# A change to a kernel

A Trainium2 kernel in Tile. Each change is traced through the code before it is run; then its result is given, and at the end why.

## The inputs

From the reference program:

~~~python
D_MODEL = 1024
BATCH = 1
SEQ = 512
DEPTH = 2
DEC_BATCH = 8
DEC_SEQ = 16
PAST_LEN = 512
CHUNK = 64
D_MIX = D_MODEL
D_LRU = D_MIX // 4
LRU_HEADS = 4
LRU_BLOCK = D_LRU // LRU_HEADS
CONV_W = 4
LRU_C = 8.0
D_SSM = D_MIX // 4
SSM_GROUP = 16
SSM_GROUPS = D_SSM // SSM_GROUP
SSM_STATE = 64
HEAD_DIM = 64
N_Q_HEADS = (D_MIX // 2) // HEAD_DIM
N_KV_HEADS = 2
GQA_GROUP = N_Q_HEADS // N_KV_HEADS
D_ATT = N_Q_HEADS * HEAD_DIM
D_KV = N_KV_HEADS * HEAD_DIM
WINDOW = 128
BAND_PREV = WINDOW // CHUNK
ROPE_THETA = 10000.0
D_IN = 2 * D_LRU + D_SSM + D_ATT + 2 * D_KV
D_FF = 4 * D_MODEL
RMS_EPS = 1e-6
NEG_INF = -1e30
kernel_name = "hybrid_rglru_s5_swa_stream_step"
F32 = jnp.float32
~~~

The reference program's inputs, by name, type and shape:

~~~text
x_prompt: float32 [1, 512, 1024]
x_sample: float32 [8, 16, 1024]
cache_conv_a: float32 [2, 8, 3, 256]
state_lru: float32 [2, 8, 256]
state_ssm_re: float32 [2, 8, 16, 64]
state_ssm_im: float32 [2, 8, 16, 64]
cache_k: float32 [2, 8, 128, 2, 64]
cache_v: float32 [2, 8, 128, 2, 64]
norm1: float32 [2, 1024]
w_in: float32 [2, 1024, 1536]
conv_w: float32 [2, 4, 256]
conv_b: float32 [2, 256]
w_rg: float32 [2, 4, 64, 64]
b_rg: float32 [2, 256]
w_ig: float32 [2, 4, 64, 64]
b_ig: float32 [2, 256]
lru_lambda: float32 [2, 256]
ssm_a_re: float32 [2, 16, 64]
ssm_a_im: float32 [2, 16, 64]
ssm_b_re: float32 [2, 16, 64, 16]
ssm_b_im: float32 [2, 16, 64, 16]
ssm_c_re: float32 [2, 16, 16, 64]
ssm_c_im: float32 [2, 16, 16, 64]
ssm_d: float32 [2, 256]
ssm_log_dt: float32 [2, 16]
w_glu: float32 [2, 256, 256]
b_glu: float32 [2, 256]
attn_sinks: float32 [2, 8]
w_out: float32 [2, 1024, 1024]
norm2: float32 [2, 1024]
w_up: float32 [2, 1024, 4096]
w_down: float32 [2, 4096, 1024]
norm_f: float32 [1024]
~~~

## The kernel

This version passes the check below. Parts that the changes do not touch are left out, as marked.

~~~python
import math
from contextlib import ExitStack
import numpy as np
import concourse.bass as bass
import concourse.tile as tile
from concourse import mybir
from concourse._compat import with_exitstack
from concourse.masks import make_identity
F32 = mybir.dt.float32
F32R = mybir.dt.float32r
I32 = mybir.dt.int32
AF = mybir.ActivationFunctionType
OP = mybir.AluOpType
AX = mybir.AxisListType
DM = 1024
NG = 320
DEPTH = 2
PAST = 512
_INS = [
    "x_prompt", "x_sample", "cache_conv_a", "state_lru", "state_ssm_re", "state_ssm_im", "cache_k", "cache_v",
    "norm1", "w_in", "conv_w", "conv_b", "w_rg", "b_rg", "w_ig", "b_ig", "lru_lambda",
    "ssm_a_re", "ssm_a_im", "ssm_b_re", "ssm_b_im", "ssm_c_re", "ssm_c_im", "ssm_d", "ssm_log_dt",
    "w_glu", "b_glu", "attn_sinks", "w_out", "norm2", "w_up", "w_down", "norm_f",
]
_OUTS = [
# ... lines 26 to 28 left out
def _rope_tables():
# ... lines 30 to 32 left out
    for g in range(2):
        pos[g, :256] = 256 * g + np.arange(256)
        pos[g, 256:] = PAST + np.tile(np.arange(16), 4)
# ... lines 36 to 41 left out
def _cols(a):
    a = np.asarray(a)
    return a.reshape(-1, 128).T
_SM = ["norm1", "norm2", "conv_w", "conv_b", "b_rg", "b_ig", "lru_lambda", "ssm_d", "b_glu", "norm_f"]
def _layout(inputs):
    I = {n: np.asarray(inputs[n]) for n in _INS}
    A = {}
# ... lines 49 to 51 left out
    def tiles(w):
        return w.reshape(8, 128, -1, 128).transpose(2, 1, 0, 3)
# ... lines 54 to 57 left out
    A["w_in"] = np.stack([tiles(I["w_in"][l][:, ccol]) for l in range(DEPTH)])
# ... lines 59 to 93 left out
    coll = R["coll"].transpose(0, 3, 2, 1).reshape(2, 36, 256)
# ... lines 95 to 104 left out
class Carve:
    def __init__(self, t):
        self.t = t
    def at(self, off, *shape, parts=128):
        n = 1
        for s in shape:
            n *= s
        v = self.t[0:parts, off:off + n]
        if len(shape) == 2:
            v = v.rearrange("p (a b) -> p a b", b=shape[1])
        elif len(shape) == 3:
            v = v.rearrange("p (a b c) -> p a b c", b=shape[1], c=shape[2])
        elif len(shape) == 4:
            v = v.rearrange("p (a b c d) -> p a b c d", b=shape[1], c=shape[2], d=shape[3])
        return v
@with_exitstack
def encoder_kernel(ctx: ExitStack, tc: tile.TileContext, a, o):
    nc = tc.nc
    PE, V, S, G = nc.tensor, nc.vector, nc.scalar, nc.gpsimd
    mm = PE.matmul
    tt = V.tensor_tensor
    act = S.activation
    def gcopy(out, in_):
        return G.tensor_scalar(out, in_, 1.0, 0.0, OP.mult, OP.add)
    def pool(name, bufs, **kw):
        return ctx.enter_context(tc.tile_pool(name=name, bufs=bufs, **kw))
# ... lines 131 to 133 left out
    tp = pool("tp", 1)
    pm = pool("pm", 1, space=bass.MemoryType.PSUM)
    banks = {"mm": 3, "sm": 4, "fin": 1}
    def bank(tag):
        return pm.tile([128, 512], F32, tag=tag, name=tag, bufs=banks[tag])
    def bank3(tag, b, c):
        return bank(tag)[:, 0:b * c].rearrange("p (b c) -> p b c", c=c)
    def transpose(out, in_):
        n = in_.shape[0]
        PE.transpose(out, in_, ident[0:n, 0:n])
    def bigr():
        return big.tile([128, 8, 2, NG], F32R, tag="big", name="bigr")
    def bigf():
        return big.tile([128, 5192], F32, tag="big", name="bigf")
    ident = cst.tile([128, 128], F32, name="ident")
    make_identity(nc, ident)
    ones = cst.tile([128, 1], F32, name="ones")
    G.memset(ones, 1.0 / DM)
    act(cst.tile([128, 1], F32, name="early"), ones, AF.Exp)
    sgn = cst.tile([128, 1], F32, name="sgn")
    G.memset(sgn[0:64], -1.0)
    G.memset(sgn[64:128], 1.0)
    msg = cst.tile([128, 1], F32, name="msg")
    G.memset(msg[0:64], 1.0)
    G.memset(msg[64:128], -1.0)
    xT = cst.tile([128, 2, 8, NG], F32, name="xT")
    sm = cst.tile([128, a["sm"].shape[1]], F32, name="sm")
# ... lines 161 to 171 left out
    nskp = cst.tile([128, 2, 4], F32, name="nskp")
    nsks = cst.tile([128, 2], F32, name="nsks")
    hcols = cst.tile([128, 12], F32, name="hcols")
    l2sp = cst.tile([128, 2, 4], F32, name="l2sp")
    Mm = cst.tile([128, 8, 4, 16], F32, name="Mm")
    G.memset(Mm, 0.0)
    tab = cst.tile([128, 3840], F32, name="tab")
    setup = [bigf(), 0]
    def stile(parts, *shape):
        n = 1
        for v in shape:
            n *= v
        v = Carve(setup[0]).at(setup[1], *shape, parts=parts)
        setup[1] += n
        return v
    def dma(out, in_):
        return nc.sync.dma_start(out, in_)
    def wload(src, n):
        raw = wp.tile([128, 4, 128], F32, tag="raw", name="raw", bufs=4)
        dma(raw, src[:, 4 * n:4 * n + 4])
        return raw
    def wunit(src, raws=None):
        out = []
        for n in range(2):
            raw = raws[n] if raws else wload(src, n)
            h = wp.tile([128, 4, 128], F32R, tag="wh", name="wh")
            l = wp.tile([128, 4, 128], F32R, tag="wl", name="wl", bufs=4)
            act(h, raw, AF.Copy)
            tt(l, raw, h.bitcast(F32), OP.subtract)
            out.append((h, l))
        return out
    def wfull(src, raws=None):
        if raws:
            return raws
        l = wp.tile([128, 4, 128], F32R, tag="wl", name="wl", bufs=4).bitcast(F32)
        h = wload(src, 0)
        dma(l, src[:, 4:8])
        return h, l
    class Unit:
        def __init__(self, src, prods, norm=None, full=False, raws=None):
            self.src, self.prods, self.norm, self.full, self.raws = src, prods, norm, full, raws
            self.w = self.mid = None
        def load(self):
            if self.w is None:
                self.w = wfull(self.src, self.raws) if self.full else wunit(self.src, self.raws)
        def half(self, pt, m, n):
            for k in range(4 * n, 4 * n + 4):
                if self.full:
                    mm(pt, lhsT=self.w[n][:, k % 4], rhs=m[:, k], start=k == 0, stop=k == 7)
                else:
                    h, l = self.w[n]
                    mm(pt, lhsT=h[:, k % 4], rhs=m[:, k, 0], start=k == 0, stop=False)
                    mm(pt, lhsT=h[:, k % 4], rhs=m[:, k, 1], start=False, stop=False)
                    mm(pt, lhsT=l[:, k % 4], rhs=m[:, k, 0], start=False, stop=k == 7)
    def stream(items):
        items = list(items)
        units = [i for i in items if isinstance(i, Unit)]
        wait, late = [], []
        def clear(all_=False):
            for f in late:
                f()
            late.clear()
            while wait and (wait[0][0].norm is None or wait[0][0].norm.r is not None):
                unit, evac, pt = wait.pop(0)
                more = evac(pt)
                if more is not None:
                    late.append(more)
        for it in items:
            if not isinstance(it, Unit):
                it()
                continue
            it.load()
            n = units.index(it) + 1
            if n < len(units):
                units[n].load()
            for m, evac in it.prods:
                m = m() if callable(m) else m
                pt = bank("mm")[:, 0:NG]
                for half in range(2):
                    it.half(pt, m, half)
                    if half == 0:
                        if it.mid:
                            it.mid()
                            it.mid = None
                        clear()
                    yield
                wait.append((it, evac, pt))
            it.w = None
        clear()
        clear()
        assert not wait
    def run(*gens):
        for g in gens:
            for _ in g:
                pass
    def weave(steps, n, fill, m):
        done = 0
        for i in range(n):
            next(steps, None)
            while done < (i + 1) * m // n:
                next(fill, None)
                done += 1
    class Norm:
        def __init__(self, g, gain, full=False):
            self.g, self.gain, self.full = g, gain, full
            if full:
                self.h = Carve(bigf()).at(0, 8, NG)
            else:
                self.h = bigr() if gain is not None else None
            self.ss = tp.tile([128, NG], F32, tag="ss", name="ss", bufs=1)
            self.todo, self.r = [], None
        def scaled(self, k):
            x = xT[:, self.g, k]
            if self.full:
                V.tensor_scalar(self.h[:, k], x, self.gain(k), None, OP.mult)
            elif self.gain is not None:
                c = self.gain(k)
                act(self.h[:, k, 0], x, AF.Copy, scale=c)
                V.scalar_tensor_tensor(self.h[:, k, 1], x, c, self.h[:, k, 0].bitcast(F32), OP.mult, OP.subtract)
        def square(self, k):
            x = xT[:, self.g, k]
            if k == 0:
                act(self.ss, x, AF.Square)
            else:
                sq = tp.tile([128, NG], F32, tag="sq", name="sq", bufs=1)
                tail = self.gain is None and k > 5
                if tail:
                    tt(sq, x, x, OP.mult)
                else:
                    act(sq, x, AF.Square)
                if k == 7 and tail:
                    self.todo.append((sq, False, True))
                elif k == 7 or tail:
                    V.scalar_tensor_tensor(self.ss, self.ss, 1e-6 * DM / 128, sq, OP.add, OP.add)
                    self.todo.append((self.ss, True, not tail))
                else:
                    G.tensor_tensor(self.ss, self.ss, sq, OP.add)
        def sums(self, v, start, stop):
            if start:
                self.bank = bank("fin")
            for i, t0 in enumerate((0, 128, 192)):
                mm(self.bank[:, 320 + i:321 + i], lhsT=v[:, t0:t0 + 128], rhs=ones, start=start and i == 0, stop=stop and i == 2)
        def flush(self):
            for t in self.todo:
                self.sums(*t)
            self.todo = []
        def add(self, k):
            self.scaled(k)
            self.square(k)
        def rsqrt(self):
            x = self.bank[:, 320:323]
            w = tp.tile([128, 2, 3], F32, tag="rsq", name="rsq", bufs=2)
            wi = tp.tile([128, 3], I32, tag="rsqi", name="rsqi", bufs=2)
# ... lines 325 to 335 left out
        def finish(self):
            with tc.high_priority():
                self.r = self.broadcast(self.rsqrt())
        def broadcast(self, y):
            b = self.bank[:, 0:NG]
            for i, (t0, p0) in enumerate(((0, 0), (128, 0), (256, 64))):
                n = 128 - p0
                mm(b[:, t0:t0 + n], lhsT=y[p0:128, i:i + 1].to_broadcast([n, 128]), rhs=ident[p0:128, p0:128], start=True, stop=True)
            r = tp.tile([128, NG], F32, tag="r", name="r", bufs=2)
            act(r, b, AF.Copy, scale=0.375)
            return r
    def small_prep():
        for n, name in enumerate(("b_rg", "b_ig", "b_glu")):
            V.tensor_scalar(hcols[:, 4 * n:4 * n + 4], cols[:, W[name]:W[name] + 4], 0.5, None, OP.mult)
        V.tensor_scalar(nskp, skp, -1.0, None, OP.mult)
        V.tensor_scalar(nsks, sks, -1.0, None, OP.mult)
# ... lines 352 to 367 left out
    def lru_const():
        lam = cols[:, W["lru_lambda"]:W["lru_lambda"] + 4]
        w = stile(128, 4, 4)
        z, z2, p, mx = (w[:, i] for i in range(4))
        both = stile(128, 2, 36)
        ab, y = both[:, 0, 0:4], both[:, 1, 0:4]
        V.tensor_scalar(mx, lam, -1.0, 0.0, OP.mult, OP.max)
        V.scalar_tensor_tensor(ab, lam, -1.0, lam, OP.mult, OP.min)
        V.tensor_copy(both[:, 0, 4:36], cT[:, 64:96])
        exp_small(both[:, 1], both[:, 0], 36)
        V.tensor_scalar(z, y, 2.0, None, OP.add)
        V.reciprocal(z, z)
        tt(z, z, y, OP.mult)
        tt(z2, z, z, OP.mult)
        V.tensor_scalar(p, z2, 1.0 / 15, 1.0 / 13, OP.mult, OP.add)
        for c in (1.0 / 11, 1.0 / 9, 1.0 / 7, 1.0 / 5, 1.0 / 3, 1.0):
            tt(p, p, z2, OP.mult)
            V.tensor_scalar(p, p, c, None, OP.add)
        tt(p, p, z, OP.mult)
        V.scalar_tensor_tensor(p, p, 2.0, mx, OP.mult, OP.add)
        V.tensor_scalar(l2sp[:, 0], p, -4.0, None, OP.mult)
        V.tensor_scalar(l2sp[:, 1], p, 2.0, None, OP.mult)
        return both[:, 1, 4:36]
    s5s = cst.tile([128, 9, 32], F32, name="s5s")
    AR, AIS, C4, S4, RHO, A4R, A4I, FR, FIS = (s5s[:, i] for i in range(9))
    def s5_small(dt):
        lr, li = cT[:, 0:32], cT[:, 32:64]
        w = stile(128, 13, 32)
        x, mag, th, k, r, ar, c1, sn, ai, den, t1, t2, nr = (w[:, i] for i in range(13))
        tt(x, lr, dt, OP.mult)
        exp_small(mag, x, 32)
        tt(th, li, dt, OP.mult)
        V.tensor_scalar(k, th, 0.15915494309189535, 12582912.0, OP.mult, OP.add)
        V.tensor_scalar(k, k, 12582912.0, None, OP.subtract)
        V.scalar_tensor_tensor(r, k, -6.28125, th, OP.mult, OP.add)
        V.scalar_tensor_tensor(r, k, -1.93500518798828125e-3, r, OP.mult, OP.add)
        V.scalar_tensor_tensor(r, k, -3.0199159819e-7, r, OP.mult, OP.add)
        V.tensor_scalar(r, r, -3.1415925, 3.1415925, OP.max, OP.min)
        act(sn, r, AF.Sin)
        act(ar, r, AF.Abs)
        V.tensor_scalar(ar, ar, -1.0, 1.57079632679, OP.mult, OP.add)
        act(c1, ar, AF.Sin)
        tt(AR, mag, c1, OP.mult)
        tt(ai, mag, sn, OP.mult)
        V.tensor_scalar(AIS, ai, sgn, None, OP.mult)
        tt(den, lr, lr, OP.mult)
        tt(t1, li, li, OP.mult)
        tt(den, den, t1, OP.add)
        V.reciprocal(den, den)
        V.tensor_scalar(nr, AR, -1.0, None, OP.add)
        tt(t1, nr, lr, OP.mult)
        tt(t2, ai, li, OP.mult)
        tt(t1, t1, t2, OP.add)
        tt(FR, t1, den, OP.mult)
        tt(t1, ai, lr, OP.mult)
        tt(t2, nr, li, OP.mult)
        tt(t1, t1, t2, OP.subtract)
        tt(t1, t1, den, OP.mult)
        V.tensor_scalar(FIS, t1, sgn, None, OP.mult)
        for _ in range(2):
            tt(t1, sn, c1, OP.mult)
            tt(t2, sn, sn, OP.mult)
            V.tensor_scalar(c1, t2, -2.0, 1.0, OP.mult, OP.add)
            V.tensor_scalar(sn, t1, 2.0, None, OP.mult)
        V.tensor_copy(C4, c1)
        V.scalar_tensor_tensor(S4, sn, -1.0, sgn.to_broadcast([128, 32]), OP.mult, OP.mult)
        tt(t1, mag, mag, OP.mult)
        tt(RHO, t1, t1, OP.mult)
        tt(A4R, RHO, C4, OP.mult)
        V.scalar_tensor_tensor(A4I, RHO, -1.0, S4, OP.mult, OP.mult)
    def cmul(eng, out, jout, wr, wis, z, jz, tmp, conj=False):
        A, B = (OP.subtract, OP.add) if conj else (OP.add, OP.subtract)
        eng.tensor_tensor(tmp, wis, jz, OP.mult)
        eng.tensor_tensor(out, wr, z, OP.mult)
        eng.tensor_tensor(out, out, tmp, A)
        if jout is not None:
            eng.tensor_tensor(tmp, wis, z, OP.mult)
            eng.tensor_tensor(jout, wr, jz, OP.mult)
            eng.tensor_tensor(jout, jout, tmp, B)
    def s5_const(L, K):
# ... lines 448 to 450 left out
        K["B"] = cst.tile([128, 8, 128], F32, name="Bm")
        K["C"] = cst.tile([128, 16, 4, 16], F32, name="Cm")
# ... lines 453 to 481 left out
        M = K["M"]
# ... lines 483 to 497 left out
        n = 2
        while n < 64:
            h = n // 2
            cm_, sm_ = cos[:, :, n:n + 1], s1[:, :, n:n + 1]
            ch, sh = cos[:, :, h:h + 1], s1[:, :, h:h + 1]
            t1 = tmp[:, :, 0:1]
            e1.tensor_tensor(cm_, ch, ch, OP.mult)
            e1.tensor_tensor(t1, sh, sh, OP.mult)
            e1.tensor_tensor(cm_, cm_, t1, OP.subtract)
            e1.tensor_tensor(sm_, ch, sh, OP.mult)
            e1.tensor_tensor(sm_, sm_, sm_, OP.add)
            m = n - 1
# ... lines 510 to 526 left out
    def layer_small(L, P):
        gg = cst.tile([128, 1024], F32, tag="gg", name="gg")
        dma(gg, a["gg"][L])
        P["bd"] = [gg[:, 256 * n:256 * n + 256].rearrange("p (t c) -> p t c", t=2) for n in range(2)]
        P["wglu"] = gg[:, 512:1024].rearrange("p (k c) -> p k c", k=2)
        P["s0"] = s0v[:, L]
        P["coll"] = cst.tile([128, 2, 36], F32, tag="coll", name="coll")
        P["send"] = cst.tile([128, 144], F32, tag="send", name="send")
        P["S5"] = {}
        yield from s5_const(L, P["S5"])
    def gelu2(eng, out, x):
        w = tp.tile([128, NG], F32, tag="gw", name="gw", bufs=1)
        act(w, x, AF.Square, scale=math.sqrt(0.044715))
        eng.scalar_tensor_tensor(w, w, 1.0, x, OP.add, OP.mult)
        act(w, w, AF.Tanh, scale=0.7978845608028654)
        V.scalar_tensor_tensor(out, w, 1.0, x, OP.add, OP.mult)
    class Proj:
        pass
    def in_alloc(q):
        q.uap = tp.tile([128, 2, 336], F32, tag="uap", name="uap", bufs=1)
        q.ub = tp.tile([128, 2, NG], F32, tag="ub", name="ub", bufs=2)
        q.q = tp.tile([128, 4, 256], F32, tag="q", name="q", bufs=2)
        q.qS = tp.tile([128, 4, 4, 16], F32, tag="qS", name="qS", bufs=2)
        q.ga = tp.tile([128, 2, NG], F32, tag="ga", name="ga", bufs=1)
        q.kS = tp.tile([128, 64], F32, tag="kS", name="kS", bufs=1)
        q.vS = tp.tile([128, 64], F32, tag="vS", name="vS", bufs=1)
    def in_evac(L, P, g, q, kind, i, pt):
        r = q.r
        early = q.early[kind] if kind in q.early else 0
        if kind == "ub" and i < early:
            act(q.ub[:, i], pt, AF.Copy)
            G.tensor_tensor(q.ub[:, i], q.ub[:, i], r, OP.mult)
        elif kind == "ua" and i < early:
            u = q.uap[:, i]
            v = u[:, 259:335].rearrange("p (b t) -> p b t", t=19)[:, :, 3:19]
            act(u[:, 3:259], pt[:, 0:256], AF.Copy)
            act(v, pt[:, 256:320].rearrange("p (b t) -> p b t", t=16), AF.Copy)
            G.tensor_tensor(u[:, 3:259], u[:, 3:259], r[:, 0:256], OP.mult)
            G.tensor_tensor(v, v, r[:, 256:320].rearrange("p (b t) -> p b t", t=16), OP.mult)
        elif kind == "ua":
            u = q.uap[:, i]
            tt(u[:, 3:259], pt[:, 0:256], r[:, 0:256], OP.mult)
            tt(u[:, 259:335].rearrange("p (b t) -> p b t", t=19)[:, :, 3:19],
               pt[:, 256:320].rearrange("p (b t) -> p b t", t=16), r[:, 256:320].rearrange("p (b t) -> p b t", t=16), OP.mult)
        elif kind == "ub":
            tt(q.ub[:, i], pt, r, OP.mult)
        elif kind == "ga":
            t = tp.tile([128, NG], F32, tag="t", name="t", bufs=2)
            tt(t, pt, r, OP.mult)
            gelu2(V, q.ga[:, i], t)
        elif kind == "v":
            vT = tp.tile([128, NG], F32, tag="t", name="t", bufs=2)
            tt(vT, pt, r, OP.mult)
            gcopy(q.vS, vT[:, 256:320])
            def turn():
                b = bank3("sm", 2, 128)
                for j in range(2):
                    transpose(b[:, j], vT[:, 128 * j:128 * j + 128])
                act(kvs[L]["vt"][:, 2 * g:2 * g + 2], b, AF.Copy)
                dma(o["vs"][L, g], q.vS)
                if g == 1:
                    dma(o["vp"][L], kvs[L]["vt"][:, 3])
            return turn
        else:
            sw = tp.tile([128, NG], F32, tag="sw", name="sw", bufs=2)
            for p in range(0, 128, 64):
                act(sw[p:p + 32], pt[p + 32:p + 64], AF.Copy)
                act(sw[p + 32:p + 64], pt[p:p + 32], AF.Copy)
            G.tensor_tensor(sw, sw, q.sinr, OP.mult)
            if kind == "q":
                t = tp.tile([128, NG], F32, tag="t", name="t", bufs=2)
                tt(t, pt, q.cosr, OP.mult)
                tt(q.q[:, i], t[:, 0:256], sw[:, 0:256], OP.add)
                v4 = lambda z: z[:, 256:320].rearrange("p (b t) -> p b t", t=16)
                tt(q.qS[:, :, i], v4(t), v4(sw), OP.add)
            else:
                t = tp.tile([128, NG], F32, tag="t", name="t", bufs=2)
                tt(t, pt, q.cosr, OP.mult)
                tt(kvs[L]["kT"][:, 256 * g:256 * g + 256], t[:, 0:256], sw[:, 0:256], OP.add)
                tt(q.kS, t[:, 256:320], sw[:, 256:320], OP.add)
                dma(o["ks"][L, g], q.kS)
                if g == 1:
                    dma(o["kp"][L], kvs[L]["kT"][:, 384:512])
    kvs = {}
    def in_proj(L, g, norm, q, raws=None):
        w_in = a["w_in"][L]
        units = [("ua", 0), ("ua", 1), ("ub", 0), ("ub", 1), ("k", 0), ("v", 0)]
        units += [("q", i) for i in range(4)] + [("ga", 0), ("ga", 1)]
        def begin():
            if g == 0:
                kvs[L] = {"kT": cst.tile([128, 512], F32, tag="kT", name="kT"), "vt": cst.tile([128, 4, 128], F32, tag="vt", name="vt")}
            in_alloc(q)
            q.early = {"ua": 2, "ub": 2} if L == 0 and g == 0 else {"ua": 2}
        def factors():
            norm.finish()
            q.r = norm.r
            cs = tp.tile([128, 2, NG], F32, tag="cs", name="cs", bufs=1)
            q.cosr, q.sinr = cs[:, 0], cs[:, 1]
            dma(cs, a["rope"][g])
            for t in (q.cosr, q.sinr):
                G.tensor_tensor(t, t, q.r, OP.mult)
        def evac(kind, i):
            def f(pt):
                with tc.high_priority() if norm.full else ExitStack():
                    return in_evac(L, None, g, q, kind, i, pt)
            return f
        items = [Unit(w_in[n], [(lambda: norm.h, evac(kind, i))], norm, norm.full, raws if n == 0 else None)
                 for n, (kind, i) in enumerate(units)]
        items[1].mid, items[2].mid = norm.flush, factors
        return [begin] + items
    def lru(L, P, g, q, mix, c):
        u = q.uap
        LP = 332
        us = u[:, :, 259:335].rearrange("p c (b t) -> p c b t", t=19)
        if g == 0:
            G.memset(u[:, :, 0:3], 0.0)
        else:
            gcopy(u[:, :, 0:3], P["coll"][:, :, 33:36])
        gcopy(us[:, :, :, 0:3], ccT[:, :, 24 * L + 12 * g:24 * L + 12 * g + 12].rearrange("p c (b t) -> p c b t", t=3))
        col = lambda name, n: cols[:, W[name] + n:W[name] + n + 1]
        x2, t2, i2 = (c.at(3200 + 2 * LP * n, 2, LP) for n in range(3))
        for ct in range(2):
            xc, t_, i_ = x2[:, ct], t2[:, ct], i2[:, ct]
            act(xc, u[:, ct, 0:LP], AF.Identity, scale=col("conv_w", 8 * L + ct), bias=col("conv_b", 2 * L + ct))
            for j in range(1, 4):
                V.scalar_tensor_tensor(xc, u[:, ct, j:j + LP], col("conv_w", 8 * L + 2 * j + ct), xc, OP.mult, OP.add)
        for ct in range(2):
            xc, t_, i_ = x2[:, ct], t2[:, ct], i2[:, ct]
            yield
            gcopy(P["coll"][:, ct, 9 + 12 * g:21 + 12 * g].rearrange("p (b t) -> p b t", t=3), us[:, ct, :, 16:19])
            gcopy(P["coll"][:, ct, 33:36], u[:, ct, 256:259])
            for n, dst in enumerate((t_, i_)):
                b = bank("sm")[:, 0:LP]
                mm(b, lhsT=P["bd"][n][:, ct], rhs=xc, start=True, stop=True)
                act(dst, b, AF.Tanh, scale=0.5, bias=hcols[:, 4 * n + 2 * L + ct:4 * n + 2 * L + ct + 1])
            V.scalar_tensor_tensor(i_, i_, 1.0, xc, OP.add, OP.mult)
            a_ = xc
            ns, sp = (l2sp[:, n, 2 * L + ct:2 * L + ct + 1] for n in range(2))
            act(a_, t_, AF.Exp, scale=ns, bias=ns)
            act(t_, t_, AF.Tanh, scale=sp, bias=sp)
        act(t2, t2, AF.Sqrt, scale=0.25)
        V.scalar_tensor_tensor(t2, x2, 1.0, t2, OP.add, OP.mult)
        tt(i2, i2, t2, OP.mult)
        G.memset(x2[:, :, 258:LP:19], 0.0)
        gcopy(i2[:, :, 258:LP:19], ccT[:, :, 48 + 8 * L + 4 * g:48 + 8 * L + 4 * g + 4])
        h = t2
        for ct in range(2):
            init = 0.0 if g == 0 else P["coll"][:, ct, 8:9]
            V.tensor_tensor_scan(h[:, ct], x2[:, ct], i2[:, ct], init, OP.mult, OP.add)
        gcopy(P["coll"][:, :, 8:9], h[:, :, 255:256])
        hs = h[:, :, 256:332].rearrange("p c (b t) -> p c b t", t=19)[:, :, :, 3:19]
        gcopy(P["coll"][:, :, 4 * g:4 * g + 4], hs[:, :, :, 15])
        ov = i2[:, :, 0:NG]
        G.tensor_tensor(ov[:, :, 0:256], h[:, :, 0:256], q.ga[:, :, 0:256], OP.mult)
        G.tensor_tensor(ov[:, :, 256:320].rearrange("p c (b t) -> p c b t", t=16), hs,
                        q.ga[:, :, 256:320].rearrange("p c (b t) -> p c b t", t=16), OP.mult)
        mix = mix()
        act(mix[:, 0:2, 0], ov, AF.Copy, scale=0.5)
        V.scalar_tensor_tensor(mix[:, 0:2, 1], ov, 0.5, mix[:, 0:2, 0].bitcast(F32), OP.mult, OP.subtract)
        if g == 1:
            dma(o["coll"][L], P["coll"])
    def s5(L, P, g, q, mix, c):
        K = P["S5"]
        u = q.ub
        D, J, Us, zz = c.at(0, 16, 80), c.at(1280, 16, 80), c.at(2560, 2, 4, 80), c.at(2560, 2, NG)
        f = lambda t: t.rearrange("p g n -> p (g n)")
        col = lambda name, n: cols[:, W[name] + n:W[name] + n + 1]
        bl, e, je = (tp.tile([128, 16, 5], F32, tag=n, name=n) for n in ("bl", "se", "sj"))
        cts = [(ct, slice(8 * ct, 8 * ct + 8)) for ct in range(2)]
        for ct, gs in cts:
            if ct:
                yield
            u2 = c.at(640 * ct, 8, 4, 16, parts=80)
            b = bank3("sm", 4, 128)[0:80]
            for t in range(4):
                transpose(b[:, t], u[:, ct, t::4])
            act(u2.rearrange("p g t c -> p t g c"), b.rearrange("p t (g c) -> p t g c", c=16), AF.Copy)
        for ct, gs in cts:
            yield
            u2 = c.at(640 * ct, 4, 128, parts=80)
            b = bank3("sm", 4, 80)
            for k in range(4):
                transpose(b[:, k], u2[:, k])
            V.tensor_copy(Us[:, ct], b)
        for ct, gs in cts:
            yield
            d, jz = D[:, gs], J[:, gs]
            bs = [bank3("sm", 4, 80) for r in range(2)]
# ... lines 715 to 728 left out
        for ct, gs in cts:
# ... lines 730 to 740 left out
        for ct, gs in cts:
            yield
            d = D[:, gs]
            y2 = c.at(1280 + 640 * ct, 4, 4, 32, parts=80)
            bs = [bank3("sm", 4, 64)[0:80] for r in range(2)]
            tc2 = lambda t: t.rearrange("p t c -> p (t c)")
            for k in range(4):
                for r, p in enumerate((slice(0, 64), slice(64, 128))):
                    mm(bs[r][:, k], lhsT=Us[p, ct, k], rhs=tc2(K["M"][p, 4 * ct + k]), start=k == 0, stop=False)
            for k in range(4):
                for r in range(2):
                    mm(bs[r][:, k], lhsT=d[:, 2 * k + r], rhs=tc2(K["C"][:, 8 * ct + 2 * k + r]), start=False, stop=k == 3)
            for r, b in enumerate(bs):
                act(y2[:, :, :, 16 * r:16 * r + 16], b.rearrange("p k (t c) -> p t k c", c=16), AF.Copy)
        for ct, gs in cts:
            y2 = c.at(1280 + 640 * ct, 4, 4, 32, parts=80)
            yield
            b = bank3("sm", 4, 80)
            for t in range(4):
                transpose(b[:, t], y2[:, t].rearrange("p k c -> p (k c)"))
            n4 = lambda t: t.rearrange("p (n t) -> p n t", t=4)
            V.scalar_tensor_tensor(n4(zz[:, ct]), n4(u[:, ct]), col("ssm_d", 2 * L + ct), b.rearrange("p t n -> p n t"), OP.mult, OP.add)
            gelu2(V, zz[:, ct], zz[:, ct])
        sl = D[:, :, 63:80:4]
        for h in range(2):
            act(je[64 * h:64 * h + 64], sl[64 - 64 * h:128 - 64 * h], AF.Copy)
        lay = lambda t: t[:, 16 * L:16 * L + 16].unsqueeze(2).to_broadcast([128, 16, 5])
        G.tensor_tensor(e, sl, lay(A4R), OP.mult)
        G.tensor_tensor(je, je, lay(A4I), OP.mult)
        G.tensor_tensor(e, e, je, OP.add)
        G.tensor_tensor(e, e, bl, OP.add)
        gcopy(P["send"][:, 128:144], e[:, :, 0])
        gcopy(P["send"][:, 64 * g:64 * g + 64].rearrange("p (b g) -> p g b", b=4), e[:, :, 1:5])
        sg = c.at(1280, 2, NG)
        yield
        for ct in range(2):
            b = bank("sm")[:, 0:NG]
            for k in range(2):
                mm(b, lhsT=P["wglu"][:, k, 128 * ct:128 * ct + 128], rhs=zz[:, k], start=k == 0, stop=k == 1)
            act(sg[:, ct], b, AF.Tanh, scale=0.25, bias=hcols[:, 8 + 2 * L + ct:9 + 2 * L + ct])
        V.scalar_tensor_tensor(sg, sg, 1.0, zz, OP.add, OP.mult)
        mix = mix()
        act(mix[:, 2:4, 0], sg, AF.Copy, scale=0.25)
        V.scalar_tensor_tensor(mix[:, 2:4, 1], sg, 0.25, mix[:, 2:4, 0].bitcast(F32), OP.mult, OP.subtract)
        if g == 1:
            dma(o["send"][L], P["send"])
    def attention(L, P, g, q, mix, c, cs):
        c, mix = c(), mix()
        kcT, p = c.at(0, 2, 2, 144), [c.at(640 + 288 * n, 2, 144) for n in range(2)]
        vc, pt = c.at(1280, 2, 2, 128), [c.at(640 + 288 * n, 2, 128) for n in range(2)]
        half = [slice(32 * n, 32 * n + 16) for n in range(2)]
        vn, pn = ([c.at(o, 2, 128)[h] for h in half] for o in (1792, 2048))
        sets = [[cs.at(3200 + 640 * n, 2, 320) for n in range(2)], [c.at(640 * n, 2, 320) for n in range(2)]]
        PTs = [c.at(1280 + 512 * n, 2, 256) for n in range(2)]
        kT, vt = kvs[L]["kT"], kvs[L]["vt"]
        def loads():
            for hf in range(2):
                dma(kcT[:, hf, :, 0:128], a["kc"][L, 2 * g + hf])
                dma(vc[:, hf], a["vc"][L, 2 * g + hf])
            gcopy(kcT[:, :, :, 128:144], q.kS.rearrange("p (h b t) -> p h b t", t=16, h=2))
        def own():
            b = bank3("sm", 4, 128)[0:16]
            for hf in range(2):
                for i in range(2):
                    transpose(b[:, 2 * hf + i], q.vS[:, 16 * (2 * hf + i):16 * (2 * hf + i) + 16])
            for hf in range(2):
                V.tensor_copy(vn[hf], b[:, 2 * hf:2 * hf + 2])
        def soft(b, x, sk, nsk, one):
            st4 = tp.tile([128, 5, 4], F32, tag="st4", name="st4", bufs=2)
# ... lines 810 to 829 left out
        def sprobs():
            bs = [bank3("sm", 2, 256) for hf in range(2)]
            for hf, b in enumerate(bs):
                for i in range(2):
                    for kv in range(2):
                        mm(b[64 * kv:64 * kv + 64, i, 0:144], lhsT=q.qS[64 * kv:64 * kv + 64, 2 * hf + i].rearrange("p i t -> p (i t)"),
                           rhs=kcT[64 * kv:64 * kv + 64, hf, i], start=True, stop=True)
            soft([b[:, :, 0:144] for b in bs], p, sks[:, L:L + 1], nsks[:, L:L + 1], True)
        def sturned(hf):
            b = bank3("sm", 4, 128)
            for n in range(2):
                transpose(b[:, n], p[hf][:, n, 0:128])
                transpose(b[0:16, 2 + n], p[hf][:, n, 128:144])
            act(pt[hf], b[:, 0:2], AF.Copy)
            V.tensor_copy(pn[hf], b[0:16, 2:4])
        def svalues(hf):
            b = bank3("sm", 2, 64)
            for n in range(2):
                for own_, (v, w) in enumerate(((vc[:, hf], pt[hf]), (vn[hf], pn[hf]))):
                    for kv in range(2):
                        ps = slice(64 * kv, 64 * kv + 64)
                        mm(b[ps, n], lhsT=v[:, n, ps], rhs=w[:, n, ps], start=own_ == 0, stop=own_ == 1)
            src = b.rearrange("p b (i q) -> p b i q", i=4)
            dst = mix[:, 4:8, :, 256 + 32 * hf:288 + 32 * hf].rearrange("p i h (b q) -> p b i h q", b=2)
            act(dst[:, :, :, 0], src, AF.Copy)
            tt(dst[:, :, :, 1], src, dst[:, :, :, 0].bitcast(F32), OP.subtract)
        def geo(cq):
            j, ch = 2 * g + cq // 2, cq % 2
            cc = 2 * j + ch
            nk = 64 * min(cc + 1, 3)
            return j, ((1,) if j == 0 else (0, 1)), nk, 64 * max(cc - 2, 0), 256 - nk, 64 - 64 * ch
# ... lines 861 to 875 left out
        def turned(cq, kv):
            j, kts, nk, k0, st, w0 = geo(cq)
            b = bank("sm").rearrange("p (t n q) -> p t n q", t=2, n=2)
            for kt in kts:
                for n in range(2):
                    transpose(b[:, kt, n], sets[cq % 2][kv][:, n, w0 + 128 * kt:w0 + 128 * kt + 128])
            t0 = kts[0]
            src = b[:, t0:2].rearrange("p t n q -> p t (n q)")
            if kv == 0:
                act(PTs[kv][:, t0:2], src, AF.Copy)
            else:
                V.tensor_copy(PTs[kv][:, t0:2], src)
        def values(cq):
            j, kts, nk, k0, st, w0 = geo(cq)
            b = bank("sm")[:, 0:256]
            for kv in range(2):
                for kt in kts:
                    mm(b[64 * kv:64 * kv + 64, :], lhsT=vt[:, j - 1 + kt, 64 * kv:64 * kv + 64], rhs=PTs[kv][:, kt],
                       start=kt == kts[0], stop=kt == 1)
            src = b.rearrange("p (i q) -> p i q", i=4)
            q0 = 64 * cq
            act(mix[:, 4:8, 0, q0:q0 + 64], src, AF.Copy)
            tt(mix[:, 4:8, 1, q0:q0 + 64], src, mix[:, 4:8, 0, q0:q0 + 64].bitcast(F32), OP.subtract)
        def turn(cq):
            for kv in range(2):
                turned(cq, kv)
        loads()
        yield
        own()
        yield
        sprobs()
        yield
        probs(0)
        yield
        sturned(0)
        yield
        sturned(1)
        yield
        svalues(0)
        svalues(1)
        yield
        probs(1)
        yield
        for cq in range(4):
            turn(cq)
            yield
            if cq < 2:
                probs(cq + 2)
                yield
            values(cq)
            yield
    TURNS = "ALSSLSSSS" "LAAAAAA" + 5 * "SAA" + "A"
    def mixers(L, P, g, q, out, scratch=None):
        c = Carve(bigf() if scratch is None else scratch)
        mix = []
        def gens(n):
            if not mix:
                mix.append(bigr())
            return mix[0]
        out["mix"] = gens
        ca = []
        def catt():
            if not ca:
                ca.append(Carve(tp.tile([128, 2304], F32, tag="att", name="att")))
            return ca[0]
        G3 = {"L": lru(L, P, g, q, lambda: gens(0), c), "S": s5(L, P, g, q, lambda: gens(0), c),
              "A": attention(L, P, g, q, lambda: gens(0), catt, c)}
        for t in TURNS:
            next(G3[t], None)
            yield
        for v in G3.values():
            assert next(v, "end") == "end"
    def out_tile(L, g, k, pt, norm):
        tt(xT[:, g, k], xT[:, g, k], pt, OP.add)
        if norm is not None:
            norm.add(k)
    def out_proj(L, g, mix, hm):
        def begin():
            hm[g] = Norm(g, lambda k: cols[:, W["norm2"] + 8 * L + k:W["norm2"] + 8 * L + k + 1])
        evac = lambda k: lambda pt: out_tile(L, g, k, pt, hm[g])
        return [begin] + [Unit(a["w_out"][L, k], [(lambda: mix["mix"](0), evac(k))]) for k in range(8)]
    mark = {}
    def up_evac(norm, am, f, pt):
        t = tp.tile([128, NG], F32, tag="t", name="t", bufs=2)
        V.scalar_tensor_tensor(t, pt, 0.0, norm.r, OP.max, OP.mult)
        act(t, t, AF.Square)
        mark["pool"] = gcopy(am[:, f, 0], t)
        mark["dve"] = tt(am[:, f, 1], t, am[:, f, 0].bitcast(F32), OP.subtract)
    def mlp(L, c, gs, hm, nxt=None, norms=None, fresh=()):
        am = {}
        def begin():
            for g in gs:
                am[g] = bigr()
        def up(g, f):
            return (lambda: hm[g].h, lambda pt: up_evac(hm[g], am[g], f, pt))
        def down(g, k):
            def evac(pt):
                if k == 0 and nxt:
                    norms[g] = nxt(g)
                out_tile(L, g, k, pt, norms[g] if nxt else None)
            return (lambda: am[g], evac)
        ups = [Unit(a["w_up"][L, 8 * c + f], [up(g, f) for g in gs], hm[gs[0]] if fresh and f < 3 else None) for f in range(8)]
        items = [begin] + ups + [Unit(a["w_down"][L, c, k], [down(g, k) for g in gs]) for k in range(8)]
        for g in fresh:
            ups[1].mid, ups[2].mid = (lambda g=g: hm[g].flush()), (lambda g=g: hm[g].finish())
        return items
    n1 = lambda L: (lambda k: cols[:, 8 * L + k:8 * L + k + 1])
    norms = {}
    def first(g):
        norms[g] = Norm(g, n1(0), full=g == 0)
        raws = []
        for k in range(0, 8, 2):
            dma(xT[:, g, k:k + 2], a["x"][g, :, k:k + 2])
            if g == 0 and k < 4:
                raws.append(wload(a["w_in"][0, 0], k // 2))
        for k in range(8):
            norms[g].add(k)
        return raws
    def finals(g):
        for k in range(8):
            c = cols[:, W["norm_f"] + k:W["norm_f"] + k + 1]
            act(xT[:, g, k], xT[:, g, k], AF.Copy, scale=c)
        norms[g].finish()
        r = norms[g].r
        b = norms[g].bank[:, 0:NG]
        for k in range(8):
            if k % 3 == 2:
                G.tensor_tensor(xT[:, g, k], xT[:, g, k], r, OP.mult)
            else:
                V.scalar_tensor_tensor(xT[:, g, k], xT[:, g, k], 0.375, b, OP.mult, OP.mult)
            if k % 2:
                dma(o["yT"][g, :, k - 1:k + 1], xT[:, g, k - 1:k + 1])
    ctx.enter_context(tc.manual_schedule(engines={mybir.EngineType.PE}))
    warm = bank("fin")
    for _ in range(12):
        mm(warm[:, 0:128], lhsT=Mm[:, 0:2].rearrange("p a b c -> p (a b c)"), rhs=Mm[:, 0:2].rearrange("p a b c -> p (a b c)"), start=True, stop=True)
    dma(sm[:, 0:80], a["sm"][:, 0:80])
    raws = first(0)
    P = {}
    q, m = [Proj(), Proj()], [{}, {}]
    A = stream(in_proj(0, 0, norms[0], q[0], raws))
    weave(iter(()), 1, A, 2)
    dma(sm[:, 80:], a["sm"][:, 80:])
    small_prep()
    s5_small(lru_const())
    small = layer_small(0, P)
    next(small)
    first(1)
    weave(iter(()), 1, A, 15)
    weave(small, 2, A, 3)
    M = mixers(0, P, 0, q[0], m[0], setup[0])
    weave(M, 9, A, 4)
    run(A)
    for L in range(DEPTH):
        last = L == DEPTH - 1
        A = stream(in_proj(L, 1, norms[1], q[1]))
        weave(M, 23 if L == 0 else 8, A, 16)
        run(M)
        M = mixers(L, P, 1, q[1], m[1])
        weave(M, 9, A, 8)
        run(A)
        hm = {}
        F = stream(out_proj(L, 0, m[0], hm))
        weave(M, 7, F, 16)
        run(F)
        F = stream(mlp(L, 0, (0,), hm, fresh=(0,)))
        weave(M, 16, F, 28)
        run(M, F)
        run(stream(out_proj(L, 1, m[1], hm)))
        run(stream(mlp(L, 0, (1,), hm, fresh=(1,))))
        F = stream(mlp(L, 1, (0, 1), hm))
        weave(iter(()), 1, F, 16)
        if not last:
            P = {}
            small = layer_small(L + 1, P)
            with tc.issue_after(mark["pool"].ins), tc.issue_after(mark["dve"].ins):
                next(small)
        run(F)
        F = stream(mlp(L, 2, (0, 1), hm))
        if not last:
            weave(small, 2, F, 40)
        run(F)
        nxt = (lambda g: Norm(g, None)) if last else (lambda g: Norm(g, n1(L + 1)))
        norms = {}
        F = stream(mlp(L, 3, (0,), hm, nxt, norms))
        if last:
            run(F)
            items = mlp(L, 3, (1,), hm, nxt, norms)
            items[2].mid, items[4].mid = norms[0].flush, lambda: finals(0)
            run(stream(items))
        else:
            run(F)
            q, m = [Proj(), Proj()], [{}, {}]
            A = stream(in_proj(L + 1, 0, norms[0], q[0]))
            weave(iter(()), 1, A, 14)
            M = mixers(L + 1, P, 0, q[0], m[0])
            weave(M, 9, A, 10)
            run(A)
            F = stream(mlp(L, 3, (1,), hm, nxt, norms))
            weave(M, 15, F, 32)
            run(F)
    norms[1].flush()
    finals(1)
def _build(arrays):
    import concourse.bacc as bacc
    nc = bacc.Bacc("TRN2", target_bir_lowering=False, num_devices=1)
    a, o = {}, {}
    for name, v in arrays.items():
        a[name] = nc.dram_tensor(name, v.shape, mybir.dt.from_np(v.dtype), kind="ExternalInput").ap()
    for name, shape in _OUTS:
        o[name] = nc.dram_tensor(name, shape, F32, kind="ExternalOutput").ap()
    with tile.TileContext(nc, schedule_with_timeline_sim=True) as tc:
        encoder_kernel(tc, a, o)
    return nc
def kernel(**inputs):
    from concourse.bass_utils import run_bass_kernel_spmd as _run
    arrays = _layout(inputs)
    nc = _build(arrays)
    r = _run(nc, [arrays], core_ids=[0])
    return _returned(r.results[0])
~~~

## The check

Each version is built for the chip and then run in the instruction-level simulator with its race detector on. The run must end, and the outputs must be finite and agree with the reference within bounds. A version can fail by a data race, a semaphore race, a deadlock, NaN or inf, wrong values, a read of memory that it has not written, or a refusal by the build. The simulator fills memory that was never written with NaN and refuses most reads of bytes that still belong to an earlier tile. Tile gives a tile its slot at its first write; tiles of one tag take their slots in the order in which the code first writes them, while other ready work may be reordered; a deadlock over slots is found when the kernel is built. The race detector takes semaphore waits and drains, with what follows from them, as order. Queue order serves between TensorE's matmuls and transposes, except in the row-tile case below; on another engine it does not order a compute instruction's write after an earlier compute instruction's read, whatever the distance. It also counts as data races, when nothing orders them, two engines on one PSUM bank and 32-partition quadrant, reads included; two matmuls from different row tiles of one tiling mode into one bank and quadrant; and two Pool instructions in which different Q7 cores both read or both write the same 16 partitions, the cores being counted from each operand's start partition. A wait on an engine's compute instruction covers its earlier compute instructions. Most reads of SBUF or PSUM bytes last written under another tensor's name are refused, padding included.

## Change 1, to the kernel above

~~~diff
--- before.py
+++ after.py
@@ -264,18 +264,28 @@
         for g in gens:
             for _ in g:
                 pass
-    def weave(steps, n, fill, m):
-        done = 0
-        for i in range(n):
+    def chain(*gens):
+        for g in gens:
+            yield from g
+    def later(f):
+        yield from f()
+    def weave(steps, weights, fill, m):
+        done, w, total = 0, 0, sum(weights)
+        for v in weights:
             next(steps, None)
-            while done < (i + 1) * m // n:
+            w += v
+            while done < int(w * m / total + 1e-6):
                 next(fill, None)
                 done += 1
+    def turns(fill, m):
+        for _ in range(m):
+            next(fill, None)
     class Norm:
         def __init__(self, g, gain, full=False):
             self.g, self.gain, self.full = g, gain, full
             if full:
-                self.h = Carve(bigf()).at(0, 8, NG)
+                c = Carve(bigf())
+                self.h, self.sq = c.at(0, 8, NG), c.at(8 * NG, 8, NG)
             else:
                 self.h = bigr() if gain is not None else None
             self.ss = tp.tile([128, NG], F32, tag="ss", name="ss", bufs=1)
@@ -290,7 +300,12 @@
                 V.scalar_tensor_tensor(self.h[:, k, 1], x, c, self.h[:, k, 0].bitcast(F32), OP.mult, OP.subtract)
         def square(self, k):
             x = xT[:, self.g, k]
-            if k == 0:
+            if self.full and self.g == 0:
+                act(self.sq[:, k], x, AF.Square)
+                if k == 0:
+                    V.tensor_scalar(self.sq[:, 0], self.sq[:, 0], 1e-6 * DM / 128, None, OP.add)
+                self.todo.append((self.sq[:, k], k == 0, k == 7))
+            elif k == 0:
                 act(self.ss, x, AF.Square)
             else:
                 sq = tp.tile([128, NG], F32, tag="sq", name="sq", bufs=1)
@@ -542,16 +557,14 @@
         V.scalar_tensor_tensor(out, w, 1.0, x, OP.add, OP.mult)
     class Proj:
         pass
-    def in_alloc(q):
-        q.uap = tp.tile([128, 2, 336], F32, tag="uap", name="uap", bufs=1)
-        q.ub = tp.tile([128, 2, NG], F32, tag="ub", name="ub", bufs=2)
-        q.q = tp.tile([128, 4, 256], F32, tag="q", name="q", bufs=2)
-        q.qS = tp.tile([128, 4, 4, 16], F32, tag="qS", name="qS", bufs=2)
-        q.ga = tp.tile([128, 2, NG], F32, tag="ga", name="ga", bufs=1)
-        q.kS = tp.tile([128, 64], F32, tag="kS", name="kS", bufs=1)
-        q.vS = tp.tile([128, 64], F32, tag="vS", name="vS", bufs=1)
+    def in_alloc(q, *names):
+        sh = {"uap": (2, 336), "ub": (2, NG), "q": (4, 256), "qS": (4, 4, 16), "ga": (2, NG), "kS": (64,), "vS": (64,)}
+        for n in names:
+            if not hasattr(q, n):
+                setattr(q, n, tp.tile([128, *sh[n]], F32, tag=n, name=n, bufs=2 if n in ("ub", "q", "qS") else 1))
     def in_evac(L, P, g, q, kind, i, pt):
         r = q.r
+        in_alloc(q, *{"ua": ("uap",), "k": ("kS",), "v": ("vS",), "q": ("q", "qS")}.get(kind, (kind,)))
         early = q.early[kind] if kind in q.early else 0
         if kind == "ub" and i < early:
             act(q.ub[:, i], pt, AF.Copy)
@@ -612,10 +625,10 @@
         w_in = a["w_in"][L]
         units = [("ua", 0), ("ua", 1), ("ub", 0), ("ub", 1), ("k", 0), ("v", 0)]
         units += [("q", i) for i in range(4)] + [("ga", 0), ("ga", 1)]
+        order = (4, 5, 6, 7, 8, 9, 0, 1, 2, 3, 10, 11) if L == 0 and g == 0 else range(12)
         def begin():
             if g == 0:
                 kvs[L] = {"kT": cst.tile([128, 512], F32, tag="kT", name="kT"), "vt": cst.tile([128, 4, 128], F32, tag="vt", name="vt")}
-            in_alloc(q)
             q.early = {"ua": 2, "ub": 2} if L == 0 and g == 0 else {"ua": 2}
         def factors():
             norm.finish()
@@ -630,8 +643,7 @@
                 with tc.high_priority() if norm.full else ExitStack():
                     return in_evac(L, None, g, q, kind, i, pt)
             return f
-        items = [Unit(w_in[n], [(lambda: norm.h, evac(kind, i))], norm, norm.full, raws if n == 0 else None)
-                 for n, (kind, i) in enumerate(units)]
+        items = [Unit(w_in[n], [(lambda: norm.h, evac(*units[n]))], norm, norm.full, raws if n == order[0] else None) for n in order]
         items[1].mid, items[2].mid = norm.flush, factors
         return [begin] + items
     def lru(L, P, g, q, mix, c):
@@ -650,11 +662,11 @@
             act(xc, u[:, ct, 0:LP], AF.Identity, scale=col("conv_w", 8 * L + ct), bias=col("conv_b", 2 * L + ct))
             for j in range(1, 4):
                 V.scalar_tensor_tensor(xc, u[:, ct, j:j + LP], col("conv_w", 8 * L + 2 * j + ct), xc, OP.mult, OP.add)
+            gcopy(P["coll"][:, ct, 9 + 12 * g:21 + 12 * g].rearrange("p (b t) -> p b t", t=3), us[:, ct, :, 16:19])
+            gcopy(P["coll"][:, ct, 33:36], u[:, ct, 256:259])
         for ct in range(2):
             xc, t_, i_ = x2[:, ct], t2[:, ct], i2[:, ct]
             yield
-            gcopy(P["coll"][:, ct, 9 + 12 * g:21 + 12 * g].rearrange("p (b t) -> p b t", t=3), us[:, ct, :, 16:19])
-            gcopy(P["coll"][:, ct, 33:36], u[:, ct, 256:259])
             for n, dst in enumerate((t_, i_)):
                 b = bank("sm")[:, 0:LP]
                 mm(b, lhsT=P["bd"][n][:, ct], rhs=xc, start=True, stop=True)
@@ -664,6 +676,7 @@
             ns, sp = (l2sp[:, n, 2 * L + ct:2 * L + ct + 1] for n in range(2))
             act(a_, t_, AF.Exp, scale=ns, bias=ns)
             act(t_, t_, AF.Tanh, scale=sp, bias=sp)
+        yield
         act(t2, t2, AF.Sqrt, scale=0.25)
         V.scalar_tensor_tensor(t2, x2, 1.0, t2, OP.add, OP.mult)
         tt(i2, i2, t2, OP.mult)
@@ -784,21 +797,21 @@
         V.scalar_tensor_tensor(mix[:, 2:4, 1], sg, 0.25, mix[:, 2:4, 0].bitcast(F32), OP.mult, OP.subtract)
         if g == 1:
             dma(o["send"][L], P["send"])
-    def attention(L, P, g, q, mix, c, cs):
+    def attention(L, P, g, q, mix, c, cs, o):
         c, mix = c(), mix()
         kcT, p = c.at(0, 2, 2, 144), [c.at(640 + 288 * n, 2, 144) for n in range(2)]
         vc, pt = c.at(1280, 2, 2, 128), [c.at(640 + 288 * n, 2, 128) for n in range(2)]
         half = [slice(32 * n, 32 * n + 16) for n in range(2)]
         vn, pn = ([c.at(o, 2, 128)[h] for h in half] for o in (1792, 2048))
-        sets = [[cs.at(3200 + 640 * n, 2, 320) for n in range(2)], [c.at(640 * n, 2, 320) for n in range(2)]]
+        sets = [[cs.at(o + 640 * n, 2, 320) for n in range(2)], [c.at(640 * n, 2, 320) for n in range(2)]]
         PTs = [c.at(1280 + 512 * n, 2, 256) for n in range(2)]
         kT, vt = kvs[L]["kT"], kvs[L]["vt"]
         def loads():
             for hf in range(2):
                 dma(kcT[:, hf, :, 0:128], a["kc"][L, 2 * g + hf])
                 dma(vc[:, hf], a["vc"][L, 2 * g + hf])
+        def own():
             gcopy(kcT[:, :, :, 128:144], q.kS.rearrange("p (h b t) -> p h b t", t=16, h=2))
-        def own():
             b = bank3("sm", 4, 128)[0:16]
             for hf in range(2):
                 for i in range(2):
@@ -924,7 +937,9 @@
                 yield
             values(cq)
             yield
-    TURNS = "ALSSLSSSS" "LAAAAAA" + 5 * "SAA" + "A"
+    TURNS = {False: "A0 L3 S1 S1 L1 S1 S1 L1 S2 S6 A1 A1 L6 A2 A1 A1 A1 A1 S2 A1 A1 S2 A1 A1 S3 A1 A1 S3 A1 A1 S2 A1 A1".split(),
+             True: "A1 A1 A1 A1 A1 A1 A1 A1 L4 A1 A1 L1 A1 S1 S1 L1 A1 A2 S1 S1 A1 A1 S2 S6 A1 L6 A1 A1 S2 S2 S2 S2 S2".split()}
+    WEIGHTS = {k: [int(t[1:]) for t in v] for k, v in TURNS.items()}
     def mixers(L, P, g, q, out, scratch=None):
         c = Carve(bigf() if scratch is None else scratch)
         mix = []
@@ -939,9 +954,9 @@
                 ca.append(Carve(tp.tile([128, 2304], F32, tag="att", name="att")))
             return ca[0]
         G3 = {"L": lru(L, P, g, q, lambda: gens(0), c), "S": s5(L, P, g, q, lambda: gens(0), c),
-              "A": attention(L, P, g, q, lambda: gens(0), catt, c)}
-        for t in TURNS:
-            next(G3[t], None)
+              "A": attention(L, P, g, q, lambda: gens(0), catt, c, 3200 if scratch is None else 1280)}
+        for t in TURNS[scratch is not None]:
+            next(G3[t[0]], None)
             yield
         for v in G3.values():
             assert next(v, "end") == "end"
@@ -982,12 +997,12 @@
     n1 = lambda L: (lambda k: cols[:, 8 * L + k:8 * L + k + 1])
     norms = {}
     def first(g):
-        norms[g] = Norm(g, n1(0), full=g == 0)
+        norms[g] = Norm(g, n1(0), full=True)
         raws = []
         for k in range(0, 8, 2):
             dma(xT[:, g, k:k + 2], a["x"][g, :, k:k + 2])
             if g == 0 and k < 4:
-                raws.append(wload(a["w_in"][0, 0], k // 2))
+                raws.append(wload(a["w_in"][0, 4], k // 2))
         for k in range(8):
             norms[g].add(k)
         return raws
@@ -1014,37 +1029,35 @@
     P = {}
     q, m = [Proj(), Proj()], [{}, {}]
     A = stream(in_proj(0, 0, norms[0], q[0], raws))
-    weave(iter(()), 1, A, 2)
+    turns(A, 2)
     dma(sm[:, 80:], a["sm"][:, 80:])
     small_prep()
     s5_small(lru_const())
     small = layer_small(0, P)
     next(small)
     first(1)
-    weave(iter(()), 1, A, 15)
-    weave(small, 2, A, 3)
+    turns(A, 10)
     M = mixers(0, P, 0, q[0], m[0], setup[0])
-    weave(M, 9, A, 4)
-    run(A)
+    tw = WEIGHTS[True]
+    F = chain(A, stream(in_proj(0, 1, norms[1], q[1])))
+    weave(M, tw[0:9], F, 9)
+    run(small)
+    weave(M, tw[9:], F, 19)
+    tw = WEIGHTS[False]
     for L in range(DEPTH):
         last = L == DEPTH - 1
-        A = stream(in_proj(L, 1, norms[1], q[1]))
-        weave(M, 23 if L == 0 else 8, A, 16)
-        run(M)
+        if L:
+            F = stream(in_proj(L, 1, norms[1], q[1]))
+            turns(F, 10)
         M = mixers(L, P, 1, q[1], m[1])
-        weave(M, 9, A, 8)
-        run(A)
         hm = {}
-        F = stream(out_proj(L, 0, m[0], hm))
-        weave(M, 7, F, 16)
-        run(F)
-        F = stream(mlp(L, 0, (0,), hm, fresh=(0,)))
-        weave(M, 16, F, 28)
+        F = chain(F, stream(out_proj(L, 0, m[0], hm)), later(lambda: stream(mlp(L, 0, (0,), hm, fresh=(0,)))))
+        weave(M, tw, F, 58 if L else 52)
         run(M, F)
         run(stream(out_proj(L, 1, m[1], hm)))
         run(stream(mlp(L, 0, (1,), hm, fresh=(1,))))
         F = stream(mlp(L, 1, (0, 1), hm))
-        weave(iter(()), 1, F, 16)
+        turns(F, 16)
         if not last:
             P = {}
             small = layer_small(L + 1, P)
@@ -1053,7 +1066,7 @@
         run(F)
         F = stream(mlp(L, 2, (0, 1), hm))
         if not last:
-            weave(small, 2, F, 40)
+            weave(small, [1, 1], F, 40)
         run(F)
         nxt = (lambda g: Norm(g, None)) if last else (lambda g: Norm(g, n1(L + 1)))
         norms = {}
@@ -1066,14 +1079,12 @@
         else:
             run(F)
             q, m = [Proj(), Proj()], [{}, {}]
-            A = stream(in_proj(L + 1, 0, norms[0], q[0]))
-            weave(iter(()), 1, A, 14)
+            F = stream(in_proj(L + 1, 0, norms[0], q[0]))
+            turns(F, 10)
             M = mixers(L + 1, P, 0, q[0], m[0])
-            weave(M, 9, A, 10)
-            run(A)
-            F = stream(mlp(L, 3, (1,), hm, nxt, norms))
-            weave(M, 15, F, 32)
-            run(F)
+            F = chain(F, stream(mlp(L, 3, (1,), hm, nxt, norms)))
+            weave(M, tw, F, 46)
+            run(M, F)
     norms[1].flush()
     finals(1)
 def _build(arrays):
~~~

### Trace

Step 1. The diff, hunk by hunk.
- `chain`, `later`, weighted `weave`, `turns`: interleaving only.
- `Norm`: a full norm carves `self.sq` at 2560..5120 of its `big` tile. For g=0 all eight squares go to `todo`.
- `in_alloc`: lazy allocation per kind (`uap`, `ub`, `q`, `qS`, `ga`, `kS`, `vS`).
- `in_proj`: unit order for L=0, g=0 becomes k, v, q0..q3, ua, ub, ga.
- `lru`: two `coll` copies move into its first turn, and one yield is added.
- `attention`: new parameter `o`; the `q.kS` copy moves into `own`; `sets[0]` sits at 1280 or 3200.
- `TURNS`/`WEIGHTS`: two schedules.
- `first`: g=1 is full too, and `raws` come from `w_in[0, 4]`.
- Driver: M0 overlaps in_proj(0,1), M1 overlaps out_proj and mlp, and `run(small)` falls after nine turns.

Step 2. Does the carve fit? 8·320 = 2560, so h ends at 2560 and sq at 5120, below 5192. Both are F32. `bigr` is also 5120 elements, so slot size does not grow.

Step 3. Are g=0's sums right? k=0 adds 1e-6·1024/128 on each partition. `ones` is 1/1024, so 128 partitions give 1e-6. `sums` has start only for k=0, i=0, in column 320. Columns 321 and 322 then have clear bits and overwrite, as the Trainium skill's PSUM page states, and k=1..7 add. Stop comes at k=7, i=2. The `ss` tile of g=0 has no access, so by Tile's rule it takes no slot. For g=1 the test `self.g == 0` fails and the old `ss` path runs.

Step 4. Do the turn counts meet `assert next(v, "end") == "end"`? Attention yields 8, then 3+3+2+2 = 18; each list has 18 A. `lru` now has 3 yields; each list has 4 L. The old list gave S 11 turns; both new ones give 11. Each list has 33 entries and weight 53.

Step 5. M0 against g=0's evacuations. In a 12-unit stream, unit n takes halves 2n-1 and 2n, and its evacuation is coded in half 2n+1, once the norm is ready. `factors` runs in half 5, so k and v leave there, q0 in 7, q1 in 9, q2 in 11 and q3 in 13. Before M, 2+10 = 12 halves have run. Turn 1 is `loads`, needing no q data. Turn 2 is `own`: kS and vS exist. Fill after turn 2 is int(2·9/12) = 1, so half 13 writes q3. Turn 3, `sprobs`, reads all of qS and finds it written. Turn 9 is the first L: six fills put the stream at half 18. ua0 left in 15 and ua1 in 17, so the conv reads are covered.

Step 6. The second M0 part has weight 41 and 19 fills from half 21. The first S comes after weight 4, one fill, at half 22; ub0 left in 19 and ub1 in 21. The fourth L comes after weight 23, ten fills, at half 31; ga1 leaves when the first stream closes in 25. The first write of g=1's `uap` is in half 29. Every read of g=0's `uap` in `lru` is in L's first turn, because the two copies were moved there: `gcopy(P["coll"][:, ct, 33:36], u[:, ct, 256:259])`. One slot suffices.

Step 7. Does that moved copy spoil g=1's initial history? The read `gcopy(u[:, :, 0:3], P["coll"][:, :, 33:36])` stands ahead of the loop. Its write and the later overwrite are dependencies Tile tracks.

Step 8. Scratch overlap in M0. `lru` owns 3200..5192. s5 owns 0..1280 (u2, D), 1280..2560 (J), 2560..3200 (Us). `sets[0]` now lies at 1280..2560. J is first written in the fifth S. The last user of set 0 is `turned(2)`, the fifteenth A. The list orders A14, A15, S5, so the read precedes J. With o=3200, the fourth L precedes the fourth A, `probs(0)`, so lru's scratch is finished first.

Step 9. Could `run(small)` use bytes that turn 4 overwrote? The printed stiles are 16+72+416 = 504 elements, below 1280. The bodies of `s5_const` and `exp_small` are left out, so nothing more is claimed. `P["coll"]`, `bd` and `send` are made before `layer_small` enters `s5_const`, so L's first turn has its tile; s5 begins after `run(small)`.

Step 10. Slots of tag `big`; bufs is in an omitted line. The old mlp(L,0) phase needs c1, mix1, hm0 and am0 together, and mlp(L,1) needs hm0, hm1, am0, am1, so at least four exist. New M0: setup, n0.h, n1.h, mix0, four. M1 at L=0: after weight 19, int(19·52/53) = 18 fills: eight finish in_proj and ten are out_proj. n1.h is free; live are mix0, c1, hm0, mix1, four; am0 follows mix0's release at the end of out_proj. Transition: at weight 19, 16 of 46 fills, in_proj's 14 remaining halves are past; c0, mix0, hm1, then am1, again four. norms[1].h follows the ups, when hm1.h is free. No cycle forms.

Step 11. M1 and transition reads. At L=1 `turns(F, 10)` evacuates ua0 and ua1 in half 5, ub0 in 7, ub1 in 9. `own` follows weight 18: at least 15 of 46 fills, so kS, vS and qS are written. The fourth L at 16 fills is past half 25, where ga1 leaves. One-slot kS and vS of g=0 were read in turn 2, before g=1's evacuations in halves 35 and 37.

Step 12. PSUM and weights. Tag `mm` has three banks: units 1 and 2 wait, unit 3 takes the third, and `mid` precedes `clear`. `fin` of g=1 opens in half 27, after g=0's broadcast copy. `r` has two slots: norms[0].r and hm[1].r at the transition. Apart from the first unit, whose `raws` are two raw tiles and no wl, `wfull` takes one raw and one wl per unit, two units ahead, within four each. `raws` belong to n=4, and `order[0]` is 4, so data and unit agree.

Step 13. Names. `for o in (1792, 2048)` is local to its generator, so `sets` sees the parameter; no printed line in attention indexes the output dictionary. `later` defers `mlp` until `hm[0]` exists. `evac(*units[n])` is evaluated per n, so no late binding.

Step 14. Weighing. No printed line yields a fault. The riskiest new access is attention's set 0 inside the setup tile, shared with J; the order A15 before S5 in `TURNS[True]` closes it. The residue is the unseen `s5_const` and `probs`. The forecast is that the version passes.

Verdict before the run: it passes the check (chance of passing: 77 in 100).

### Result

The version passed the check. It also gave the right result on a Trainium2 chip.

## Why change 1 passed

A near version read memory that it had not written, or went out of bounds:

~~~text
RuntimeError: Attempt to read data for sbuf tensor kS_6950 (id: 847) accessed memory that's potentially conflicting with
  - kS_974 (line 566, id: 103)
~~~

From that version to this one (the hunks that bear on the fault; 7 others are left out):

~~~diff
--- before.py
+++ after.py
@@ -558,14 +558,12 @@
     class Proj:
         pass
-    def in_alloc(q):
-        q.uap = tp.tile([128, 2, 336], F32, tag="uap", name="uap", bufs=1)
-        q.ub = tp.tile([128, 2, NG], F32, tag="ub", name="ub", bufs=2)
-        q.q = tp.tile([128, 4, 256], F32, tag="q", name="q", bufs=2)
-        q.qS = tp.tile([128, 4, 4, 16], F32, tag="qS", name="qS", bufs=2)
-        q.ga = tp.tile([128, 2, NG], F32, tag="ga", name="ga", bufs=1)
-        q.kS = tp.tile([128, 64], F32, tag="kS", name="kS", bufs=1)
-        q.vS = tp.tile([128, 64], F32, tag="vS", name="vS", bufs=1)
+    def in_alloc(q, *names):
+        sh = {"uap": (2, 336), "ub": (2, NG), "q": (4, 256), "qS": (4, 4, 16), "ga": (2, NG), "kS": (64,), "vS": (64,)}
+        for n in names:
+            if not hasattr(q, n):
+                setattr(q, n, tp.tile([128, *sh[n]], F32, tag=n, name=n, bufs=2 if n in ("ub", "q", "qS") else 1))
     def in_evac(L, P, g, q, kind, i, pt):
         r = q.r
+        in_alloc(q, *{"ua": ("uap",), "k": ("kS",), "v": ("vS",), "q": ("q", "qS")}.get(kind, (kind,)))
         early = q.early[kind] if kind in q.early else 0
         if kind == "ub" and i < early:
@@ -813,6 +811,6 @@
                 dma(kcT[:, hf, :, 0:128], a["kc"][L, 2 * g + hf])
                 dma(vc[:, hf], a["vc"][L, 2 * g + hf])
+        def own():
             gcopy(kcT[:, :, :, 128:144], q.kS.rearrange("p (h b t) -> p h b t", t=16, h=2))
-        def own():
             b = bank3("sm", 4, 128)[0:16]
             for hf in range(2):
~~~

The easiest place to break is attention's read of `q.kS` in layer 1. `turns(F, 10)` runs ten halves, and with `range(12)` the `k` unit is fifth, so its evacuation is coded in half 11. The mixer list opens with `A0`, before any further fill. In the near version that first turn ran `loads`, holding `gcopy(kcT[:, :, :, 128:144], q.kS...)`: the read of the new kS stood ahead of its only writer. With `bufs=1` its bytes were an earlier kS tile's, which fits `kS_6950` conflicting with `kS_974`. The message does not say which group or layer these are; layer 1 is likely.

Now the copy stands in `own`, the second A turn. Weights 0+3+1+1+1+1+1+1+2+6 = 17 precede it, so int(17·46/53) = 14 fills have run for group 0, and int(17·58/53) = 18 for group 1. These reach halves 24 and 28, past half 11. In layer 0, group 0 writes kS in half 5 and group 1 in half 11 of its own stream, before their mixers begin.

Creating kS in `in_evac` is not what orders the read; it would make such an early use a missing attribute (not run). The deciding rule is the check's: most reads of bytes that still belong to an earlier tile are refused.

The trace in hindsight. Steps 5 and 11 decided it: `loads` needs no q data, and `own` comes after the `k` evacuation. Step 11 is false at "own follows weight 18: at least 15 of 46 fills": `weave` calls `next(steps, None)` before adding the turn's weight, so `own` follows weight 17 and 14 fills, half 24. Weight 18 and 15 fills belong to `sprobs`. The conclusion stands, since kS, vS and the last qS part leave in halves 11, 13 and 21. Step 12 also errs at "two units ahead": `stream` loads the current unit and the next one, `units[n].load()`, so it runs one unit ahead and two are held, still within four each. The other recounted numbers hold. Steps 9, 10 and 14 left doubts over the omitted `s5_const` and `probs` and the `big` buffer count; the pass settles these for the simulator, and the reported chip run gave the right result.

To carry over. When a weave starts a consumer before its producer stream has finished, count for every layer and group the stream half that writes each single-slot tile against the turn that first reads it, including zero-weight turns.
